# A change to a kernel

A Trainium2 kernel in raw Bass. Each change is traced through the code before it is run; then its result is given, and at the end why.

## The inputs

From the reference program:

~~~python
D_MODEL = 1024
BATCH = 1
SEQ = 256
DEPTH = 2
CHUNK = 64
N_A = DEPTH // 2
N_B = DEPTH - N_A
N_DENSE = (DEPTH + 1) // 2
N_MOE = DEPTH // 2
RET_HEADS = 8
RET_DK = D_MODEL // RET_HEADS
RET_DV = 2 * D_MODEL // RET_HEADS
RET_IN = 2 * RET_HEADS * RET_DK + 2 * RET_HEADS * RET_DV
ROPE_BASE = 10000.0
SB_HEADS = 16
SB_DH = D_MODEL // SB_HEADS
Q_BLOCK = 128
FF_DENSE = 2816
N_EXPERTS = 8
TOP_K = 2
FF_EXPERT = 3584
EPS = 1e-6
kernel_name = "yoco_retention_stickbreaking_moe_adaln"
_drawn_inputs = setup_inputs
def setup_inputs(seed: int = 0) -> dict:
    key = jax.random.key(seed)
    ks = jax.random.split(key, 24)
    D = D_MODEL
    def nrm(k, shape, fan_in, s=1.0):
        return jax.random.normal(k, shape, jnp.float32) * (s * fan_in ** -0.5)
    def gain(k, shape):
        return 1.0 + 0.02 * jax.random.normal(k, shape, jnp.float32)
    x = jax.random.normal(ks[0], (BATCH, SEQ, D), jnp.float32)
    c = jax.random.normal(ks[1], (BATCH, D), jnp.float32)
    offset = jax.random.randint(ks[2], (BATCH, 1), 0, 4096, dtype=jnp.int32)
    positions = offset + jnp.arange(SEQ, dtype=jnp.int32)[None, :]
    return {
        "x": x,
        "c": c,
        "positions": positions,
        "ada_w": nrm(ks[3], (DEPTH, D, 6 * D), D, 0.5),
        "ada_b": 0.02 * jax.random.normal(ks[4], (DEPTH, 6 * D), jnp.float32),
        "norm_mix": gain(ks[5], (DEPTH, D)),
        "norm_ff": gain(ks[6], (DEPTH, D)),
        "ret_w_in": nrm(ks[7], (N_A, D, RET_IN), D),
        "ret_gn": gain(ks[8], (N_A, RET_HEADS * RET_DV)),
        "ret_w_out": nrm(ks[9], (N_A, RET_HEADS * RET_DV, D), RET_HEADS * RET_DV),
        "kv_ada_w": nrm(ks[10], (D, 2 * D), D, 0.5),
        "kv_ada_b": 0.02 * jax.random.normal(ks[11], (2 * D,), jnp.float32),
        "kv_norm": gain(ks[12], (D,)),
        "kv_w": nrm(ks[13], (D, 2 * SB_HEADS * SB_DH), D),
        "sb_w_q": nrm(ks[14], (N_B, D, SB_HEADS * SB_DH), D),
        "sb_w_out": nrm(ks[15], (N_B, SB_HEADS * SB_DH, D), SB_HEADS * SB_DH),
        "ff_w_in": nrm(ks[16], (N_DENSE, D, 2 * FF_DENSE), D),
        "ff_w_out": nrm(ks[17], (N_DENSE, FF_DENSE, D), FF_DENSE),
        "moe_router": nrm(ks[18], (N_MOE, D, N_EXPERTS), D),
        "moe_w_in": nrm(ks[19], (N_MOE, N_EXPERTS, D, 2 * FF_EXPERT), D),
        "moe_w_out": nrm(ks[20], (N_MOE, N_EXPERTS, FF_EXPERT, D), FF_EXPERT),
        "final_norm": gain(ks[21], (D,)),
    }
def setup_inputs(seed=0):
    import zlib
    import numpy as np
    out = dict(_drawn_inputs(seed))
    spreads = {}
    factors = {'norm_mix': 5.543,
     'norm_ff': 4.844,
     'ret_gn': 8.0,
     'kv_ada_b': 6.269,
     'kv_norm': 25.569,
     'final_norm': 7.467}
    for name, (base, spread) in spreads.items():
        noise = np.random.default_rng([zlib.crc32(name.encode()), seed]).standard_normal(out[name].shape)
        drawn = base * np.exp(spread * noise) if base else spread * noise
        out[name] = __import__('jax').numpy.asarray(drawn.astype(out[name].dtype))
    for name, factor in factors.items():
        out[name] = (out[name] * factor).astype(out[name].dtype)
    return out
~~~

## The kernel

This version passes the check below. Parts that the changes do not touch are left out, as marked.

~~~python
from contextlib import ExitStack
import numpy as np
import concourse.bass as bass
from concourse import mybir
P = 128
S = 256
D = 1024
NB = S // P
KC = D // P
TW = 512
RET_HEADS, DK, DV, CHUNK = 8, 128, 256, 64
PAIRS = RET_HEADS // 2
# ... lines 13 to 19 left out
RAW, RING = 6, 3
DMA_SCRATCH = 2048
PAIR_STEPS = 5
HALF = 2048
# ... lines 24 to 69 left out
SH, SC, G = 0, 8, 16
MIX0, FF0, KVM, MIX1, FF1 = 0, 24, 48, 64, 88
V_MIX, V_FF, V_KVN, V_GN, V_C = 112, 128, 144, 152, 168
def trunk(nc, x_d, c_d, pos_d, ada_w, ada_b, norm_mix, norm_ff, ret_w_in, ret_gn, ret_w_out, kv_ada_w,
# ... lines 74 to 79 left out
    with ctx:
        def sb(name, shape, dt=f32):
            return ctx.enter_context(nc.sbuf_tensor(name, shape, dt))
        def sem(name):
            return ctx.enter_context(nc.semaphore(name))
        raw = sb("raw", [P, RAW, HALF])
        w_hi = sb("w_hi", [P, RING, HALF], f32r)
# ... lines 87 to 90 left out
        ada = sb("ada", [P, 2, HALF])
# ... lines 92 to 95 left out
        FA = sb("FA", [P, 9216])
        ident = sb("ident", [P, P])
        ones = sb("ones", [P, P])
        before = sb("before", [P, P])
        after = sb("after", [P, P])
        slot_no = sb("slot_no", [P, P])
        causal = sb("causal", [P, P])
        vec = sb("vec", [P, 176])
        modc = sb("modc", [P, 112])
        cond = sb("cond", [P, KC])
# ... lines 106 to 115 left out
        ps = ctx.enter_context(nc.psum_tensor("ps", [P, 8, 512], f32))
        def fa(off, *shape):
            n = int(np.prod(shape))
            v = FA[:, off:off + n]
            if len(shape) == 1:
                return v
            names = "abcd"[:len(shape)]
            return v.rearrange(f"p ({' '.join(names)}) -> p {' '.join(names)}", **dict(zip(names, shape)))
# ... lines 124 to 136 left out
        PT = fa(6144, 2, 384)
        decay = fa(6912, 2, 384)
        rope_t = fa(7680, 2, 512)
# ... lines 140 to 145 stand in the diff
        h32 = fa(6144, NB, KC, P)
        h32_0 = fa(2048, NB, KC, P)
        def h32_at(q, b):
# ... lines 149 to 159 left out
        ada_flat = ada[:, :, :].rearrange("p a b -> p (a b)")
# ... lines 161 to 164 left out
        def at_buf(c, n):
            if c % 3 == 2:
                src, off = (gate_m, gate_f)[n], 0
            else:
                src, off = FA, 6144 + c % 3 * 1536 + n * 768
            return src[:, off:off + 768].rearrange("p (h t) -> p h t", h=2)
# ... lines 171 to 209 left out
        const_ok = sem("const_ok"); pchain = sem("pchain")
        vecT_done = sem("vecT_done"); vec_ok = sem("vec_ok"); cond_ok = sem("cond_ok")
        w_in = [sem(f"w_in{n}") for n in range(RAW)]
# ... lines 213 to 218 stand in the diff
        ss_ok = sem("ss_ok"); rt_ok = sem("rt_ok"); xn_ok = sem("xn_ok")
        xT_done = sem("xT_done"); h32a_ok = sem("h32a_ok"); h32b_ok = sem("h32b_ok"); h_hi_ok = sem("h_hi_ok"); h_ok = sem("h_ok")
        scol_ok = sem("scol_ok")
# ... lines 222 to 259 left out
        def _(sp):
            def free(c, m=0):
                if c >= RAW:
                    sp.wait_ge(lo_done, before_half(c - RAW + 1, m))
# ... lines 264 to 270 left out
            def load_half(c, m, w, row, col):
                free(c, m)
                sp.dma_start(slot4(c, 0, TW), cols_of(w, row, col, TW)).then_inc(w_in[c % RAW], 32)
            def load_half2(c, m, w, row, col_a, col_b):
                free(c, m)
                for n, col in enumerate((col_a, col_b)):
                    sp.dma_start(slot4(c, n * FW, FW), cols_of(w, row, col, FW)).then_inc(w_in[c % RAW], 16)
            def load_rows(c, m, w, row):
                free(c, m)
                sp.dma_start(raw[:, c % RAW, :].rearrange("p (t n) -> p t n", t=2),
                             w[ds(row, 2 * P), :].rearrange("(t p) n -> p t n", p=P)).then_inc(w_in[c % RAW], 32)
            def load_ada(u, h, k=0):
                t = u if u < 3 else u + 1
                w, t0 = (ada_w[0], 0) if t < 12 else (kv_ada_w, 12) if t < 16 else (ada_w[1], 16)
                if u > 0:
                    sp.wait_ge(ada_step, 8 * (u - 1) + 4 * (h + 1) + 16 * k)
                sp.dma_start(ada[:, h, :].rearrange("p (t n) -> p t n", t=4),
                             cols_of(w, h * 4 * P, k * 2 * TW + (t - t0) * TW, TW)).then_inc(ada_in[h], 16)
            for row, src in ((0, ada_b[0]), (48, kv_ada_b), (64, ada_b[1])):
                n = src.shape[0] // P
                sp.dma_start(rows[row:row + n, 0, :], src.rearrange("(r c) -> r c", c=P)).then_inc(small_in, 16)
            load_ada(0, 0)
            load_ada(0, 1)
            sp.dma_start(x[:, :, :], x_d[0].rearrange("(b p) d -> p b d", p=P)).then_inc(x_in, 16)
            with nc.allow_non_contiguous_dma(reason="256 positions, one per partition"):
                sp.dma_start(pos_i[:, :], pos_d[0].rearrange("(b p) -> p b", p=P)).then_inc(pos_in, 16)
            sp.dma_start(freq, freq_d.to_broadcast([P, DK // 2])).then_inc(pos_in, 16)
            w_r = ret_w_in[0]
            K0, V0, G0 = RET_HEADS * DK, 2 * RET_HEADS * DK, 2 * RET_HEADS * DK + RET_HEADS * DV
            def load_decay(i):
                sp.dma_start(decay, decay_d[ds(i * P, P), :].rearrange("p (h t) -> p h t", h=2)).then_inc(decay_in, 16)
            for h in range(2):
                sp.dma_start(ada_first[:, h, :].rearrange("p (t n) -> p t n", t=4),
                             cols_of(ada_w[0], h * 4 * P, 3 * TW, TW)).then_inc(first_in, 16)
            load_ada(1, 0)
            load_ada(1, 1)
            load_half2(0, 0, w_r, 0, 0, K0)
            load_ada(2, 0)
# ... lines 309 to 315 stand in the diff
                load_ada(3, 0, k)
                load_half2(7, k, w_r, 4 * P, k * 2 * DK + 2 * DK, k * 2 * DK + (2 * DK + K0))
                load_ada(3, 1, k)
                load_half(8, k, w_r, 0, k * 2 * DV + (V0 + 2 * DV))
                sp.wait_ge(ada_step, 26 + 16 * k)
# ... lines 321 to 326 left out
            for m in range(8):
                load_rows(U_OUT + m, 0, ret_w_out[0], m * 2 * P)
                if m == 2:
                    sp.wait_ge(pt_ok, PAIRS - 1)
# ... lines 331 to 357 left out
            with sp.Fori(0, 3) as k:
# ... lines 359 to 382 left out
            def freed(r, p):
                if r < RAW and p == 0:
                    sp.wait_ge(lo_done, before_half(U_MOE + r - RAW + 1))
                    return
                old, turn = (r - RAW) % MOE_U, p - (r < RAW)
                if old in DIRECT_R:
                    sp.wait_ge(raw_gone, gone(old + 1, turn))
                else:
                    sp.wait_ge(lo_done, moe_half(old, turn) + 2)
            def load_ab(n, p, e):
                u = UNIT[n][2]
                for k in range(4):
                    r = max(RAW * n - 2, 0) + k
                    freed(r, p)
                    sp.dma_start(slot4(U_MOE + r, 0, TW), cols_of(w_ab, e * D + k % 2 * 4 * P, k // 2 * FE + u * TW, TW))\
                      .then_inc(w_in[(U_MOE + r) % RAW], 32)
            def load_out(n, p, e):
                u = UNIT[n][2]
                for h in range(2):
                    r = RAW * n + 8 + h if n < UNITS - 1 else MOE_U - 2 + h
                    freed(r, p)
                    sp.dma_start(raw[:, (U_MOE + r) % RAW, :].rearrange("p (t n) -> p t n", t=2),
                                 w_dn[ds(e * FE + (u * TW + h * 2 * P), 2 * P), :].rearrange("(t p) n -> p t n", p=P))\
                      .then_inc(w_in[(U_MOE + r) % RAW], 32)
            def experts(p):
                def expert(n):
                    return sp.value_load(ids[0:1, n:n + 1], min_val=0, max_val=NE - 1)
# ... lines 410 to 412 left out
                for n in range(1, UNITS):
                    is_few, turn, u = UNIT[n]
                    if n == FEW_AT[0]:
                        sp.wait_ge(id_ok, 1)
                    if u == 0 and is_few:
                        few = expert(NF + turn)
                    elif u == 0:
# ... lines 420 to 426 left out
            sp.wait_ge(npass_ok, 1)
            npass = sp.value_load(npass_t[0:1, 0:1], min_val=1, max_val=2)
            with sp.If(npass - 1):
                experts(1)
            sp.dma_start(fnorm, final_norm.rearrange("(a d) -> a d", a=1).to_broadcast([P, D])).then_inc(fnorm_in, 16)
            for b in range(NB):
                sp.wait_ge(o_ok, b + 1)
                sp.dma_start(out_d[0, b * P:(b + 1) * P, :], x[:, b, :]).then_inc(stored, 16)
            sp.wait_ge(stored, NB * 16)
        @block.gpsimd
# ... lines 437 to 442 stand in the diff
            pool.affine_select(out=ident[:, :], in_=ones[:, :], compare_op=ALU.is_equal, fill=0.0, base=0,
                               pattern=[[-1, P]], channel_multiplier=1)
            pool.affine_select(out=before[:, :], in_=ones[:, :], compare_op=ALU.is_gt, fill=0.0, base=0,
                               pattern=[[1, P]], channel_multiplier=-1)
            pool.affine_select(out=after[:, :], in_=ones[:, :], compare_op=ALU.is_gt, fill=0.0, base=0,
                               pattern=[[-1, P]], channel_multiplier=1)
            pool.affine_select(out=causal[:, :], in_=ones[:, :], compare_op=ALU.is_gt, fill=0.0, base=0,
                               pattern=[[1, P]], channel_multiplier=-1).then_inc(const_ok, 1)
            def diagonal(g, dg, col, tiles):
                pool.wait_ge(mod_ok, tiles)
                pool.tensor_tensor(dg, ident[:, :].unsqueeze(1).to_broadcast([P, KC, P]),
                                   modc[:, col:col + KC].unsqueeze(2).to_broadcast([P, KC, P]),
                                   ALU.mult).then_inc(diag_ok, 1)
            def rope(i):
                cs, sn = (t[:, :, :].unsqueeze(2).to_broadcast([P, NB, 4, DK // 2]) for t in (cos, sin))
                src = qk.rearrange("p b (g r f) -> p b g r f", g=4, r=2)
                dst = qkr.rearrange("p b (g r f) -> p b g r f", g=4, r=2)
                t1, t2, o1, o2 = src[:, :, :, 0, :], src[:, :, :, 1, :], dst[:, :, :, 0, :], dst[:, :, :, 1, :]
# ... lines 461 to 469 left out
                pool.tensor_tensor(o2, ta, tb, ALU.add).then_inc(roped, 1)
# ... lines 471 to 477 left out
            diagonal(0, diag0, MIX0 + G, 5)
            diagonal(1, diag1, FF0 + G, 11)
            mask = causal[:, :].unsqueeze(1).unsqueeze(1).to_broadcast([P, 2, 2, P])
            for c in range(KC):
# ... lines 482 to 484 left out
                if c == KC - 1:
                    pool.wait_ge(ada_step, 27 * 8)
# ... lines 487 to 490 left out
        def _(pe):
# ... lines 492 to 497 left out
            def by_rows(c, m, a_hi, a_lo, kc0, blocks, bank0, first, last_one):
                s = c % RING
                for t in range(2):
                    landed(c, m, t)
                    for b in range(blocks):
                        tok = slice(b * P, (b + 1) * P)
                        for n in range(2):
                            cols = slice(t * D + n * TW, t * D + (n + 1) * TW)
                            last = passes(ps[:, bank0 + 2 * b + n, :], a_hi[:, kc0 + t, tok], a_lo[:, kc0 + t, tok],
                                          w_hi[:, s, cols], w_lo[:, s, cols], first and t == 0, last_one and t == 1)
                    last.then_inc(w_used, 1)
            def block_rows(c, a_hi, a_lo, kc0, b, bank0, first, last_one):
                s, tok = c % RING, slice(b * P, (b + 1) * P)
                for t in range(2):
                    if b == 0:
                        landed(c, 0, t)
                    for n in range(2):
                        cols = slice(t * D + n * TW, t * D + (n + 1) * TW)
                        last = passes(ps[:, bank0 + n, :], a_hi[:, kc0 + t, tok], a_lo[:, kc0 + t, tok],
                                      w_hi[:, s, cols], w_lo[:, s, cols], first and t == 0, last_one and t == 1)
# ... lines 518 to 520 left out
            def reduce_ada(u, bank, k=0):
                pe.wait_ge(ada_step, 8 * (u + 1) + 16 * k)
                for c in range(4):
                    last = pe.transpose(ps[:, bank, c * P:(c + 1) * P], acc[:, u % 2, c * P:(c + 1) * P], ident[:, :])
                last.then_inc(acc_red, 1)
# ... lines 526 to 535 left out
            def run_up(bank, a, b, times):
                for _ in range(times):
                    pe.matmul(ps[:, bank, :], a, b, start=True, stop=True)
            def broadcast_gate(g, dg, bank, parts=range(2)):
                pe.wait_ge(diag_ok, g + 1)
                for n in parts:
                    last = pe.matmul(ps[:, bank + n, :], ones[:, :],
                                     dg[:, 4 * n:4 * n + 4, :].rearrange("p c q -> p (c q)"), start=True, stop=True)
                if 1 in parts:
                    last.then_inc(gbc_done, 1)
            pe.wait_ge(const_ok, 1)
# ... lines 547 to 568 stand in the diff
                    for b in range(NB):
                        last = pe.transpose(ps[:, 6 + c // 2, (c % 2) * S + b * P:(c % 2) * S + (b + 1) * P],
                                            gs[:, b, c * P:(c + 1) * P], ident[:, :])
                last.then_inc(outT_done, 1)
            def tile(c, m, banks, halves=range(2)):
                for h in halves:
                    s = (c + h) % RING
                    for t in range(4):
# ... lines 577 to 580 left out
                        for b, bank in enumerate(banks):
                            tok = slice(b * P, (b + 1) * P)
                            last = passes(ps[:, bank, :], hT_hi[:, kc, tok], hT_lo[:, kc, tok],
                                          w_hi[:, s, cols], w_lo[:, s, cols], kc == 0, kc == KC - 1)
                        if t % 2:
                            last.then_inc(w_used, 1)
            def block_half(c, h, b, bank, q):
                s, tok = (c + h) % RING, slice(b * P, (b + 1) * P)
                pe.wait_ge(h_hi_ok, 4 * q + 2 * b + h + 1)
                for t in range(4):
# ... lines 591 to 593 left out
                    pe.matmul(ps[:, bank, :], hT_hi[:, kc, tok], w_hi[:, s, cols], start=kc == 0, stop=False)
                    pe.matmul(ps[:, bank, :], hT_hi[:, kc, tok], w_lo[:, s, cols], start=False, stop=False)
                pe.wait_ge(h_ok, 4 * q + 2 * b + h + 1)
                for t in range(4):
                    kc, cols = 4 * h + t, slice(t * TW, (t + 1) * TW)
                    last = pe.matmul(ps[:, bank, :], hT_lo[:, kc, tok], w_hi[:, s, cols], start=False, stop=kc == KC - 1)
# ... lines 600 to 615 left out
            def pair_of_heads(i, m):
                later = not isinstance(i, int)
                if later:
                    pe.wait_ge(qk_ev, i)
                    pe.wait_ge(mod_ok, 2 * i + 1)
# ... lines 621 to 624 left out
                if later:
                    pe.wait_ge(mod_ok, 2 * i + 2)
                    mix(i - 1)
                    pe.wait_ge(qk_ev, i + 1)
                    reduce_ada(4, 0, m - 1)
# ... lines 630 to 642 left out
                reduce_ada(3, 4, m)
                if later:
                    pe.wait_ge(r32_ok, i)
                else:
                    pe.wait_ge(mod_ok, 3)
# ... lines 648 to 659 left out
            for m in range(1, 5):
# ... lines 661 to 663 left out
                if m == 1:
                    pe.wait_ge(mod_ok, 2 * PAIRS + 2)
                    mix(PAIRS - 1)
                    reduce_ada(10, 6)
                if m == 3:
                    pe.wait_ge(mod_ok, 11)
# ... lines 670 to 685 left out
            def ff_in(c, m, j):
                if isinstance(j, int) and j == 0:
                    pe.wait_ge(mod_ok, 13)
# ... lines 689 to 714 left out
            def ff_two(i, m):
                for o in range(2):
                    c = U_FF + 2 + 3 * o
                    ff_in(c, m, 2 * i + (1 + o))
                    pe.wait_ge(mod_ok, 2 * i + (13 + o))
# ... lines 720 to 728 left out
            pe.wait_ge(mod_ok, 23)
# ... lines 730 to 733 left out
            pe.wait_ge(mod_ok, 24)
# ... lines 735 to 776 left out
            def reduce_last(u):
                pe.wait_ge(ada_step, 8 * (u + 1))
# ... lines 779 to 781 left out
                last.then_inc(acc_red, 1)
            def scores(c):
                pe.wait_ge(kq_ev, 2 + 2 * (c // 4))
                if c == 1:
                    pe.wait_ge(mod_ok, 25)
# ... lines 787 to 919 left out
            pe.matmul(ps[:, 1, 0:8], ones[:, :], sel[:, 1, :], start=False, stop=True).then_inc(cnt_done, 1)
# ... lines 921 to 1191 left out
        def _(act):
            steps = Chain(act, achain)
            def split_quarters(c, m, first, end):
                for n in range(first, end):
# ... lines 1196 to 1200 left out
                    act.activation(w_hi[:, cn % RING, cols], raw[:, cn % RAW, cols], ACT.Copy).then_inc(hi_done, 1)
            def split(c, m=0):
                split_quarters(c, m, 0, 2)
            def root_table():
                act.activation(stat[:, 18:19], eps[:, :], ACT.Sqrt)
# ... lines 1206 to 1219 left out
            def modulate(q, n, b, shift, hT_free, dst=hT_hi):
                act.wait_ge(xT_done, 4 * n + 2 * b + 1)
                act.wait_ge(scol_ok, q + 1)
                if q == 3:
                    act.wait_ge(h_ok, 4 * 2 + 2 * b + 1)
                for c in range(4):
                    ins = act.activation(h32_at(q, b)[:, c, :], ps[:, 2 * b, c * P:(c + 1) * P], ACT.Identity,
                                         bias=modc[:, shift + c:shift + c + 1], scale=scol[:, q, c:c + 1])
                ins.then_inc(h32a_ok, 1)
                for i in range(2):
                    act.wait_ge(h32b_ok if i else h32a_ok, NB * q + b + 1)
                    if hT_free and i == 0 and b == 0:
                        act.wait_ge(w_used, before_half(hT_free))
                    act.activation(dst[:, 4 * i:4 * i + 4, b * P:(b + 1) * P], h32_at(q, b)[:, 4 * i:4 * i + 4, :],
                                   ACT.Copy).then_inc(h_hi_ok, 1)
            def gate_out(g, tile, bank):
                act.wait_ge(gbc_done, g + 1)
                act.activation(tile[:, :].rearrange("p (n q) -> p n q", n=2), ps[:, bank:bank + 2, :],
                               ACT.Copy).then_inc(gbc_ev, 1)
            for row, g, src in ((112, 0, norm_mix.rearrange("l (r c) -> (l r) c", c=P)),
                                (0, 1, norm_ff.rearrange("l (r c) -> (l r) c", c=P)),
                                (16, 1, kv_norm.rearrange("(r c) -> r c", c=P)),
                                (24, 1, ret_gn[0].rearrange("(r c) -> r c", c=P)),
# ... lines 1243 to 1261 stand in the diff
            def pair_of_heads(i, m):
                later = not isinstance(i, int)
                if later:
                    split(2, m)
                split(3, m)
# ... lines 1267 to 1269 left out
                act.activation(qk, ps[:, 0:2, :], ACT.Copy).then_inc(qk_ev, 1)
                split(4, m)
                if later:
                    head_roots(i - 1)
                split(5, m)
# ... lines 1275 to 1277 left out
                act.activation(v_t, ps[:, 2:4, :], ACT.Copy).then_inc(v_ev, 1)
                split(6, m)
# ... lines 1280 to 1284 left out
                act.activation(qkT.rearrange("p (n c) s -> p n (c s)", n=2), ps[:, 4:6, :], ACT.Copy)\
                   .then_inc(qkT_ev, 1)
                split(7, m)
# ... lines 1288 to 1290 left out
                act.activation(gs, ps[:, 2:4, :], ACT.Silu).then_inc(gs_ok, 1)
# ... lines 1292 to 1294 left out
            split(26)
            split(27)
            head_roots(PAIRS - 1)
            split(28)
            split(29)
            high_r(PAIRS - 1)
            gate_out(0, gate_m, 4)
            split(30)
            split(31)
            gate_out(1, gate_f, 6)
            root_table()
# ... lines 1306 to 1308 left out
            modulate(1, 1, 0, FF0 + SH, U_OUT)
            split_quarters(U_FF, 0, 3, 6)
            root_mean_square(1, 1)
            modulate(1, 1, 1, FF0 + SH, 0)
            def ff_act(j, c, m):
# ... lines 1314 to 1317 left out
                act.activation(f_sa, ps[:, bank:bank + 2, 0:FW], ACT.Silu).then_inc(fsa_ok, 1)
            def ff_high(j):
                act.wait_ge(fT_done, j + 1)
                act.activation(fT_hi.rearrange("p c s -> p (c s)"), ps[:, 2, :], ACT.Copy).then_inc(fTh_ok, 1)
# ... lines 1322 to 1333 left out
            root_table()
            root_mean_square(2, 0)
            split_quarters(U_KV, 0, 4, 5)
            modulate(2, 2, 0, KVM + SH, U_KV - 2)
            root_mean_square(2, 1)
            split_quarters(U_KV, 0, 5, 6)
            modulate(2, 2, 1, KVM + SH, 0)
            def kq_out(n):
# ... lines 1342 to 1344 left out
                act.activation(dst.rearrange("p (n c) s -> p n (c s)", n=2), ps[:, bank:bank + 2, :], ACT.Copy,
                               scale=DH ** -0.5 if n % 2 else 1.0).then_inc(kq_ev, 1)
            def values_out(t):
                act.wait_ge(w_used, before_half(U_KV + 10 * t + 2))
                act.activation(v_all[:, :, t * TW:(t + 1) * TW], ps[:, 4:6, :], ACT.Copy).then_inc(kv_ev, 1)
            def decline(c):
# ... lines 1351 to 1357 left out
                act.activation(at_buf(c, 0), at_buf(c, 0), ACT.Ln, bias=ones[:, 0:1]).then_inc(sm_ok, 1)
# ... lines 1359 to 1361 left out
            def high_o(c):
                act.wait_ge(av_done, c + 1)
                act.activation(oT_hi[:, c, :], ps[:, 6 + c % 2, 0:S], ACT.Copy).then_inc(oh_ok, 1)
# ... lines 1365 to 1426 left out
            def raw_out(b):
                act.wait_ge(xr_done, 2 * b + 1)
                act.activation(h32[:, b, 0:4, :].rearrange("p c q -> p (c q)"), ps[:, 6, :],
                               ACT.Copy).then_inc(xra_ok, 1)
            def normed_high(b, n, width):
                cols = slice(n * width, (n + 1) * width)
                act.wait_ge(rr_ok, b + 1)
                act.activation(hk_hi[:, b, cols], x[:, b, cols], ACT.Copy, scale=stat[:, 6 + b:7 + b]).then_inc(hk_hi_ok, 1)
# ... lines 1435 to 1447 left out
            act.activation(h32[:, 1, 4:8, :].rearrange("p c q -> p (c q)"), ps[:, 4, :], ACT.Copy).then_inc(xrb_ok, 1)
# ... lines 1449 to 1453 left out
            def first_rows(p):
                ne = NF * p
                act.wait_ge(gr_done, 2 * p + 1)
                act.activation(ht[:, 0:TW], ps[:, 6, :], ACT.Copy).then_inc(hta_ok, 1)
                for i in range(2):
# ... lines 1459 to 1472 left out
                    act.activation(hg_hi[:, 4 * i:4 * i + 4, :], hg32[:, 4 * i:4 * i + 4, :],
                                   ACT.Copy).then_inc(hgh_ok, 1)
# ... lines 1475 to 1477 left out
            def quarters(r, p, first, end):
                for n in range(first, end):
# ... lines 1480 to 1486 left out
                    act.activation(w_hi[:, ring(rn), cols], raw[:, (U_MOE + rn) % RAW, cols], ACT.Copy).then_inc(hi_done, 1)
            def tile_silu(n, r, p):
                act.wait_ge(w_used, moe_half(r + 2, p))
                act.activation(e_sa, ps[:, 0, :], ACT.Silu).then_inc(esa_ok, 1)
            def tile_high(n, p):
                act.wait_ge(eT_done, UNITS * p + n + 1)
                if n in DIRECT:
                    act.activation(e32.rearrange("p c s -> p (c s)"), ps[:, 2, :], ACT.Copy).then_inc(eTl_ok, 1)
                else:
                    act.activation(eT_hi.rearrange("p c s -> p (c s)"), ps[:, 2, :], ACT.Copy).then_inc(eTh_ok, 1)
            def gathered_out(t, p):
                act.wait_ge(ga_done, (NF - 1) * p + t)
                act.activation(ht.rearrange("p (n q) -> p n q", n=2), ps[:, 2:4, :], ACT.Copy).then_inc(ht_ok, 1)
# ... lines 1500 to 1505 left out
            def gathered_high(ne):
                act.wait_ge(hg32a_ok, ne + 1)
                act.activation(hg_hi[:, 0:4, :], hg32[:, 0:4, :], ACT.Copy).then_inc(hgh_ok, 1)
                act.wait_ge(hg32b_ok, ne + 1)
                act.activation(hg_hi[:, 4:8, :], hg32[:, 4:8, :], ACT.Copy).then_inc(hgh_ok, 1)
            def few_out(p):
                act.wait_ge(f_ga_done, p + 1)
                act.activation(ht.rearrange("p (n q) -> p n q", n=2), ps[:, 2:4, :], ACT.Copy).then_inc(f_ht_ok, 1)
# ... lines 1514 to 1519 left out
            def y_high(gated, count, done):
                act.wait_ge(gated, count)
                act.activation(y_hi, y32, ACT.Copy).then_inc(done, 1)
            def step(n, p):
# ... lines 1524 to 1526 left out
                if few:
                    act.wait_ge(raw_gone, gone(r + 2, p))
                    act.activation(zs[:, 0, :], ps[:, 0, :], ACT.Copy).then_inc(esa_ok, 1)
# ... lines 1530 to 1546 left out
                if few:
                    w = NW * ET * p + (ET * turn + tile_no + 1)
                    act.wait_ge(fg_sum_ok, w)
                    act.activation(fe_sa, fe_g, ACT.Silu).then_inc(fe_sa_ok, 1)
# ... lines 1551 to 1557 left out
                if n in TURN_HOT:
                    act.wait_ge(hotT_done, NF * p + (TURN_HOT[n] + 1))
                    act.activation(hotT, ps[:, 3, 0:S], ACT.Copy).then_inc(hotT_ok, 1)
                if n in TURN_FEW:
                    act.wait_ge(f_hotT_done, NW * p + (TURN_FEW[n] + 1))
                    act.activation(f_hotT, ps[:, 3, 0:S], ACT.Copy).then_inc(f_hotT_ok, 1)
            act.wait_ge(npass_ok, 1)
            npass = act.value_load(npass_t[0:1, 0:1], min_val=1, max_val=2)
            with act.Fori(0, npass) as p:
# ... lines 1567 to 1576 left out
                act.activation(y_hi[:, 0:TW], y32[:, 0:TW], ACT.Copy).then_inc(yh_h, 1)
                act.wait_ge(yg_ok, NF * p + NF)
                act.activation(y_hi[:, TW:D], y32[:, TW:D], ACT.Copy).then_inc(yh_ok, 1)
# ... lines 1580 to 1597 left out
        def _(dve):
            steps = Chain(dve, vchain)
            v = nc.vector
            def split_quarters(c, m, first, end):
                for n in range(first, end):
                    cn, cols = c + n // 2, slice(n % 2 * HALF // 2, (n % 2 + 1) * HALF // 2)
                    dve.wait_ge(hi_done, before_half(cn, m) + (n % 2 + 1))
                    v.tensor_tensor(w_lo[:, cn % RING, cols], raw[:, cn % RAW, cols],
                                    w_hi[:, cn % RING, cols].bitcast(f32), ALU.subtract).then_inc(lo_done, 1)
            def split(c, m=0):
                split_quarters(c, m, 0, 2)
            def ada_steps(u, first, end, k=0):
                a, k8 = acc[:, u % 2, :], 16 * k
                for kc in range(first, end):
                    h, cols = kc // 4, slice(kc % 4 * TW, (kc % 4 + 1) * TW)
                    if kc == 0 and u >= 2:
                        dve.wait_ge(acc_red, u - 1 + 2 * k)
                    if kc % 4 == 0:
                        dve.wait_ge(ada_in[h], 16 * (u + 1) + 32 * k)
                    if kc == 0:
                        ins = v.tensor_scalar(a, ada[:, h, cols], cond[:, 0:1], None, ALU.mult)
                    else:
                        dve.wait_ge(ada_step, 8 * u + kc + k8)
                        ins = v.scalar_tensor_tensor(a, ada[:, h, cols], cond[:, kc:kc + 1], a, ALU.mult, ALU.add)
                    ins.then_inc(ada_step, 1)
            def woven(c, m, quarters, u, chunks, k=0):
                (q0, q1), (s0, s1) = quarters, chunks
                done = s0
                for q in range(q0, q1):
                    split_quarters(c, m, q, q + 1)
                    upto = s0 + (s1 - s0) * (q - q0 + 1) // (q1 - q0)
                    ada_steps(u, done, upto, k)
                    done = upto
            def mod_out(u, bank, k=0):
                t = u if u < 3 else u + 1
                dve.wait_ge(acc_red, u + 1 + 2 * k)
                if u > 0:
                    dve.wait_ge(mod_ok, u + 2 * k)
                steps.link(v.tensor_reduce(tsum[:, :], ps[:, bank, :].rearrange("p (c q) -> p c q", c=4), AX.X, ALU.add))
                col = slice(4 * t, 4 * t + 4) if isinstance(k, int) and k == 0 else ds(8 * k + 4 * t, 4)
                v.tensor_tensor(modc[:, col], tsum[:, :], vec[:, col], ALU.add).then_inc(mod_ok, 1)
            def scale_col(q, at_scale, gain, tiles):
                dve.wait_ge(mod_ok, tiles)
                v.scalar_tensor_tensor(scol[:, q, :], modc[:, at_scale:at_scale + KC], 1.0, vec[:, gain:gain + KC],
                                       ALU.add, ALU.mult).then_inc(scol_ok, 1)
# ... lines 1643 to 1647 left out
            def modulate(q, n, b, shift, dst=hT_lo, hi=hT_hi):
                dve.wait_ge(xT_done, 4 * n + 2 * b + 2)
                dve.wait_ge(scol_ok, q + 1)
                if q == 3:
                    dve.wait_ge(h_ok, 4 * 2 + 2 * b + 2)
                for c in range(4, KC):
                    ins = v.tensor_scalar(h32_at(q, b)[:, c, :], ps[:, 2 * b + 1, (c - 4) * P:(c - 3) * P],
                                          scol[:, q, c:c + 1], modc[:, shift + c:shift + c + 1], ALU.mult, ALU.add)
                ins.then_inc(h32b_ok, 1)
                for i in range(2):
                    dve.wait_ge(h_hi_ok, 4 * q + 2 * b + i + 1)
                    v.tensor_tensor(dst[:, 4 * i:4 * i + 4, b * P:(b + 1) * P], h32_at(q, b)[:, 4 * i:4 * i + 4, :],
                                    hi[:, 4 * i:4 * i + 4, b * P:(b + 1) * P].bitcast(f32),
                                    ALU.subtract).then_inc(h_ok, 1)
            def add_gated(n, b, gate, tmp):
# ... lines 1663 to 1667 left out
                if n == 2 and b == 1:
                    for k in range(2):
                        cols = slice(k * TW, (k + 1) * TW)
                        steps.link(v.tensor_tensor(tmp[:, b, cols], ps[:, 4 - 4 * k + b, :], gate[:, cols], ALU.mult))
                        v.tensor_tensor(x[:, b, cols], x[:, b, cols], tmp[:, b, cols], ALU.add).then_inc(x_ok, 1)
# ... lines 1673 to 1679 left out
                    ins = v.tensor_tensor(t, ps[:, bank:bank + 2, :], gate[:, :].rearrange("p (n q) -> p n q", n=2),
                                          ALU.mult)
                steps.link(ins)
# ... lines 1683 to 1690 stand in the diff
                ins = v.tensor_scalar(ang[:, b, :], freq, stat[:, 8 + b:9 + b], None, ALU.mult)
            steps.link(ins)
            big = 1.5 * 2.0 ** 23
            steps.link(v.tensor_scalar(kk, ang, float(1 / (2 * np.pi)), big, ALU.mult, ALU.add))
# ... lines 1695 to 1698 left out
            steps.link(v.scalar_tensor_tensor(red, kk, -p1, ang, ALU.mult, ALU.add))
            steps.link(v.scalar_tensor_tensor(red, kk, -p2, red, ALU.mult, ALU.add))
            steps.link(v.scalar_tensor_tensor(red, kk, -p3, red, ALU.mult, ALU.add))
            pi = float(np.nextafter(np.float32(np.pi), np.float32(0)))
            steps.link(v.tensor_scalar(red, red, pi, -pi, ALU.min, ALU.max))
            steps.link(v.scalar_tensor_tensor(tmp_r, red, -1.0, red, ALU.mult, ALU.max))
# ... lines 1705 to 1724 stand in the diff
                    col = V_GN + 4 * i + c
                    sc_ap = vec[:, col:col + 1] if isinstance(i, int) else vec[:, ds(4 * i + (V_GN + c), 1)]
                    ins = v.tensor_scalar(r32[:, c, :], ps[:, 6 + c // 2, (c % 2) * S:(c % 2 + 1) * S], sc_ap, None,
# ... lines 1728 to 1763 left out
            def pair_of_heads(i, m):
                later = not isinstance(i, int)
                if later:
# ... lines 1767 to 1770 left out
                    mod_out(4, 0, m - 1)
# ... lines 1772 to 1778 left out
                mod_out(3, 4, m)
# ... lines 1780 to 1788 left out
            mod_out(10, 6)
# ... lines 1790 to 1793 left out
            mod_out(11, 4)
# ... lines 1795 to 1799 left out
            mod_out(12, 5)
            modulate(1, 1, 0, FF0 + SH)
# ... lines 1802 to 1806 left out
            modulate(1, 1, 1, FF0 + SH)
# ... lines 1808 to 1848 left out
            def mod_last(u):
                dve.wait_ge(acc_red, u + 1)
                dve.wait_ge(mod_ok, u)
# ... lines 1852 to 1854 left out
                v.tensor_tensor(modc[:, 4 * u + 4:4 * u + 8], tsum[:, :], vec[:, 4 * u + 4:4 * u + 8],
                                ALU.add).then_inc(mod_ok, 1)
# ... lines 1857 to 1936 left out
            v.tensor_reduce(shw, rsh.rearrange("p k e -> p e k"), AX.X, ALU.add).then_inc(rws_ok, 1)
# ... lines 1938 to 1954 left out
            def choose(b):
# ... lines 1956 to 1967 left out
                v.tensor_tensor(sel[:, b, :], oh1[:, b, :], oh2[:, b, :], ALU.add).then_inc(sel_ok, 1)
# ... lines 1969 to 2005 left out
            v.tensor_scalar(npass_t[:, :], stat[:, 16:17], 1.0, None, ALU.add).then_inc(npass_ok, 1)
            def quarters(r, p, first, end):
                for n in range(first, end):
# ... lines 2009 to 2013 left out
                    v.tensor_tensor(w_lo[:, ring(rn), cols], raw[:, (U_MOE + rn) % RAW, cols],
                                    w_hi[:, ring(rn), cols].bitcast(f32), ALU.subtract).then_inc(lo_done, 1)
# ... lines 2016 to 2034 left out
            def few_product(n, w, p):
                dve.wait_ge(eT_done, UNITS * p + n + 1)
                for bank, out, ok in ((2, fe_g, fg_sum_ok), (3, fe32, fu_sum_ok)):
                    halves = ps[:, bank, :].rearrange("p (c k s) -> p c s k", c=4, k=2)
                    v.tensor_reduce(out, halves, AX.X, ALU.add).then_inc(ok, 1)
# ... lines 2040 to 2042 left out
            def y_gated(bank, ok, r, p):
# ... lines 2044 to 2048 left out
                v.tensor_tensor(y32.rearrange("p (n q) -> p n q", n=2), ps[:, bank:bank + 2, :],
                                gate_f[:, :].rearrange("p (n q) -> p n q", n=2), ALU.mult).then_inc(ok, 1)
            def y_low(high, count, ok):
                dve.wait_ge(high, count)
                v.tensor_tensor(y_lo, y32, y_hi.bitcast(f32), ALU.subtract).then_inc(ok, 1)
            def accumulate(done, count, banks, col, ok):
                for b in range(NB):
                    dve.wait_ge(done, count + (b + 1))
                    xb = x[:, b, :].rearrange("p (n q) -> p n q", n=2)
                    v.scalar_tensor_tensor(xb, ps[:, banks[b]:banks[b] + 2, :], gate_t[:, b, col:col + 1], xb,
                                           ALU.mult, ALU.add).then_inc(ok, 1)
# ... lines 2060 to 2206 left out
            v.tensor_scalar(stat[:, 50:52], stat[:, 20:22], 1.0 / D, EPS, ALU.mult, ALU.add).then_inc(bias_ok, 1)
# ... lines 2208 to 2215 left out
        self.engine, self.semaphore, self.n, self.base, self.kept = engine, semaphore, 0, 0, []
# ... lines 2217 to 2234 left out
    both = np.concatenate([table[:, :P, :], table[:, P:, P:]], axis=2)
# ... lines 2236 to 2253 left out
~~~

## The check

Each version is built for the chip and then run in the instruction-level simulator with its race detector on. The run must end, and the outputs must be finite and agree with the reference within bounds. A version can fail by a data race, a semaphore race, a deadlock, NaN or inf, wrong values, a read of memory that it has not written, or a refusal by the build. The simulator fills memory that was never written with NaN and refuses most reads of bytes that still belong to an earlier tile.

## Change 1, to the kernel above

~~~diff
--- before.py
+++ after.py
@@ -140,6 +140,8 @@
         rT_hi = ra(0, 16, S)
         rT_lo = ra(4096, 16, S)
         ada_first = raw[:, 4:6, :]
+        cond_q = fa(4096, KC, 32)
+        ada_sum = fa(4352, 4, TW)
         diag0, diag1 = fa(1024, KC, P), fa(0, KC, P)
         xn = fa(6144, NB, D)
         xn0 = fa(2048, NB, D)
@@ -213,6 +215,7 @@
         hi_done = sem("hi_done"); lo_done = sem("lo_done"); w_used = sem("w_used")
         ada_in = [sem("ada_in0"), sem("ada_in1")]
         ada_step = sem("ada_step"); first_done = sem("first_done"); first_ok = sem("first_ok"); first_in = sem("first_in")
+        sum_done = sem("sum_done"); sum_ok = sem("sum_ok")
         acc_red = sem("acc_red"); mod_ok = sem("mod_ok")
         vchain = sem("vchain"); achain = sem("achain")
         decay_in = sem("decay_in")
@@ -309,7 +312,7 @@
             load_ada(2, 1)
             load_half2(1, 0, w_r, 4 * P, 0, K0)
             load_tile(2, 0, w_r, 0, V0)
-            sp.wait_ge(first_done, 1)
+            sp.wait_ge(sum_done, 1)
             load_tile(4, 0, w_r, 0, G0)
             with sp.Fori(0, PAIRS - 1) as k:
                 load_half2(6, k, w_r, 0, k * 2 * DK + 2 * DK, k * 2 * DK + (2 * DK + K0))
@@ -437,6 +440,7 @@
         def _(pool):
             steps = Chain(pool, pchain)
             steps.link(pool.memset(ones[:, :], 1.0))
+            pool.memset(cond_q, 0.0)
             pool.memset(eps[:, :], EPS)
             steps.link(pool.iota(slot_no[:, :], pattern=[[1, P]], base=0, channel_multiplier=0,
                                  allow_small_or_imprecise_dtypes=True))
@@ -547,22 +551,39 @@
             pe.wait_ge(small_in, 8 * 16)
             pe.transpose(ps[:, 4, 0:P], rows[:, 0, :], ident[:, :])
             pe.transpose(ps[:, 4, P:P + 48], rows[0:48, 1, :], ident[0:48, 0:48]).then_inc(vecT_done, 1)
-            reduce_ada(0, 6)
+            def first_sums(j, bank):
+                for h in range(2):
+                    if j == 1:
+                        pe.wait_ge(first_in, 32)
+                    else:
+                        pe.wait_ge(ada_in[h], 16 * (j - (j > 1) + 1))
+                    src = ada_first[:, h, :] if j == 1 else ada[:, h, :]
+                    for q in range(4):
+                        last = pe.matmul(ps[32 * q:32 * q + 32, bank, :], cond_q[:, 4 * h + q, :], src[:, q * TW:(q + 1) * TW],
+                                         start=h == 0, stop=h == 1)
+                    if j != 1:
+                        last.then_inc(ada_step, 4)
+                    elif h == 1:
+                        last.then_inc(sum_done, 1)
+            def first_columns(j):
+                pe.wait_ge(sum_ok, j + 1)
+                for c in range(4):
+                    last = pe.matmul(ps[:, 4, S + 4 * j + c:S + 4 * j + c + 1], ada_sum[:, j, c * P:(c + 1) * P], ones[:, 0:1],
+                                     start=True, stop=True)
+                last.then_inc(first_done if j == 1 else acc_red, 1)
+            pe.wait_ge(cond_ok, 1)
+            first_sums(0, 6)
+            first_columns(0)
             transpose_x(0, 0)
             transpose_x(0, 1)
-            pe.wait_ge(cond_ok, 1)
-            pe.wait_ge(first_in, 32)
-            for c in range(4):
-                for kc in range(KC):
-                    cols = slice(kc % 4 * TW + c * P, kc % 4 * TW + (c + 1) * P)
-                    last = pe.matmul(ps[:, 5, c:c + 1], ada_first[:, kc // 4, cols], cond[:, kc:kc + 1],
-                                     start=kc == 0, stop=kc == KC - 1)
-            last.then_inc(first_done, 1)
-            reduce_ada(1, 7)
-            pe.wait_ge(mod_ok, 1)
-            reduce_ada(2, 6)
+            first_sums(1, 5)
+            first_columns(1)
+            first_sums(2, 7)
+            first_columns(2)
+            first_sums(3, 6)
+            first_columns(3)
             pe.wait_ge(hi_done, 1)
-            run_up(4, w_hi[:, 0, 0:P], w_hi[:, 0, 0:TW], 12)
+            run_up(7, w_hi[:, 0, 0:P], w_hi[:, 0, 0:TW], 6)
             def transpose_r(i):
                 pe.wait_ge(r_ok, i + 1)
                 for c in range(4):
@@ -1243,19 +1264,30 @@
                                 (40, 1, c_d[0].rearrange("(r c) -> r c", c=P))):
                 act.dma_start(rows[row:row + src.shape[0], g, :], src).then_inc(small_in, 16)
             act.wait_ge(vec_ok, 1)
+            act.activation(cond_q[:, :, 0], vec[:, V_C:V_C + KC], ACT.Silu).then_inc(cond_ok, 1)
             act.activation(cond[:, :], vec[:, V_C:V_C + KC], ACT.Silu).then_inc(cond_ok, 1)
+            def sums_out(j, bank):
+                if j == 1:
+                    act.wait_ge(sum_done, 1)
+                else:
+                    act.wait_ge(ada_step, 8 * (j - (j > 1) + 1))
+                act.activation(ada_sum[:, j, :], ps[:, bank, :], ACT.Copy).then_inc(sum_ok, 1)
+            root_table()
+            sums_out(0, 6)
             act.wait_ge(x_in, 16)
-            root_table()
             for b in range(NB):
                 root_mean_square(0, b)
+            sums_out(1, 5)
             act.wait_ge(ang_ok, 1)
             act.activation(sin[:, :, :], red, ACT.Sin).then_inc(rt_ok, 1)
             act.activation(cos[:, :, :], tmp_r, ACT.Sin).then_inc(rt_ok, 1)
+            sums_out(2, 7)
             split(0)
+            sums_out(3, 6)
+            modulate(0, 0, 0, MIX0 + SH, 0)
             split(1)
+            modulate(0, 0, 1, MIX0 + SH, 0)
             split(2)
-            for b in range(NB):
-                modulate(0, 0, b, MIX0 + SH, 0)
             def high_r(i):
                 act.wait_ge(r32_ok, i + 1)
                 act.activation(rT_hi[:, ds(i * 4, 4), :], r32, ACT.Copy).then_inc(rTh_ok, 1)
@@ -1683,8 +1715,7 @@
                 v.tensor_tensor(x[:, b, :], x[:, b, :], tmp[:, b, :], ALU.add).then_inc(x_ok, 1)
             dve.wait_ge(vecT_done, 1)
             v.tensor_copy(vec[:, :], ps[:, 4, 0:176]).then_inc(vec_ok, 1)
-            dve.wait_ge(cond_ok, 1)
-            ada_steps(0, 0, 8)
+            dve.wait_ge(cond_ok, 2)
             dve.wait_ge(pos_in, 32)
             steps.link(v.tensor_copy(stat[:, 8:10], pos_i[:, :]))
             for b in range(NB):
@@ -1705,20 +1736,25 @@
             v.tensor_scalar(tmp_r, tmp_r, -1.0, float(np.pi / 2), ALU.mult, ALU.add).then_inc(ang_ok, 1)
             for b in range(NB):
                 normed(0, b)
-            ada_steps(1, 0, 8)
-            mod_out(0, 6)
-            ada_steps(2, 0, 8)
-            mod_out(1, 7)
-            dve.wait_ge(first_done, 1)
-            v.tensor_tensor(modc[:, 12:16], ps[:, 5, 0:4], vec[:, 12:16], ALU.add).then_inc(first_ok, 1)
-            mod_out(2, 6)
+            def first_out(j, t, ok):
+                if j == 1:
+                    dve.wait_ge(first_done, 1)
+                else:
+                    dve.wait_ge(acc_red, j - (j > 1) + 1)
+                v.tensor_tensor(modc[:, 4 * t:4 * t + 4], ps[:, 4, S + 4 * j:S + 4 * j + 4], vec[:, 4 * t:4 * t + 4],
+                                ALU.add).then_inc(ok, 1)
+            first_out(0, 0, mod_ok)
+            first_out(1, 3, first_ok)
+            first_out(2, 1, mod_ok)
+            split(0)
+            first_out(3, 2, mod_ok)
             dve.wait_ge(first_ok, 1)
             scale_col(0, MIX0 + SC, V_MIX, 3)
-            split(0)
             modulate(0, 0, 0, MIX0 + SH)
             split(1)
             modulate(0, 0, 1, MIX0 + SH)
             split(2)
+            dve.wait_ge(ada_step, 3 * 8)
             def low_r(i):
                 dve.wait_ge(outT_done, i + 1)
                 for c in range(4):
~~~

### Trace

**Step 1. Hunks in order.**
- SBUF views: `cond_q = fa(4096, KC, 32)` covers FA columns 4096..4351. `ada_sum = fa(4352, 4, TW)` covers 4352..6399.
- Semaphores `sum_done` and `sum_ok` are added.
- SP: `load_tile(4, ...)` now waits on `sum_done` instead of `first_done`.
- Pool: `pool.memset(cond_q, 0.0)`.
- PE: `first_sums` and `first_columns` replace three `reduce_ada` calls and the bank 5 columns. They touch banks 4, 5, 6, 7 and `ada_step`, `sum_done`, `acc_red`, `first_done`. `run_up` moves from bank 4 to bank 7.
- ACT: a second Silu into `cond_q`, `sums_out`, and interleaved `split` and `modulate`.
- DVE: `ada_steps` 0 to 2 and `mod_out` 0 to 2 leave. `first_out` and a closing wait on `ada_step` arrive.

**Step 2. Who fills `cond_q` before PE reads it?** Pool zeroes all 256 columns, and ACT writes column 0 of each group of 32. The chain is the memset, `const_ok` on the last Pool `affine_select`, the PE vec transposes, `vecT_done`, the DVE copy with `vec_ok`, then ACT's Silu. Each Pool core finishes its share of one instruction before starting the next, and the signalling instruction completes only when all cores are done, so the memset precedes the Silu. PE then waits `cond_ok` 1, which is the `cond_q` write. DVE waits `cond_ok` 2, which covers `cond`. Every byte is written.

**Step 3. Do the sums give the right numbers?** For h=0, q=3, `cond_q[:, 3, :]` is [128, 32], `src[:, 1536:2048]` is [128, 512], and the output is partitions 96..127 of one bank. The weight for `kc = 4h+q` meets the column block `kc % 4 = q`. Row 32q gets the partial and the other 31 rows get zeros. `start` at h=0 clears bits in its own quadrant only, by the Trainium skill's PSUM page, so four open groups on four quadrants do not disturb each other. h=1 accumulates. ACT copies all 128 written partitions. Then `ada_sum[:, j, c*P:(c+1)*P]` against `ones[:, 0:1]` adds the four partials into column 256+4j+c. The value is right. Output starts 0, 32, 64 and 96 are legal column tiles, 512 fp32 is one bank, and N=1 was used before.

**Step 4. Does j map to the right tile?** j=0 uses u=0 and t=0; j=1 uses `ada_first`, t=3; j=2 uses u=1, t=1; j=3 uses u=2, t=2. The `ada_in` waits are 16, 32 and 48. The four `first_out` calls write `modc` 0..3, 12..15, 4..7 and 8..11. `scale_col` reads 8..15 after `mod_ok` 3 and `first_ok` 1. This agrees.

**Step 5. Do the semaphore counts survive?** PE raises `ada_step` to 4, 8, 12, 16, 20, 24. `load_ada(1, h)` waits 4 and 8, `load_ada(2, h)` waits 12 and 16, and `load_ada(3, h, 0)` waits 20 and 24. Each value means PE has finished that half of `ada`. DVE's `dve.wait_ge(ada_step, 3 * 8)` puts its first increment after PE's last one, so increments do not mix. `acc_red` goes 1, 2, 3 and `first_out` waits 1, 2, 3. `mod_ok` reaches 3, as `mod_out(3, 4, m)` needs. The increment of 4 on a matmul is unusual, since compute semaphores are described with steps of 1. No printed line refuses it, so it stays a small doubt.

**Step 6. Is there a waiting cycle?** PE after `first_columns(0)` needs normed x, hence ACT's roots. ACT reaches them after `sums_out(0)`, which needs only `ada_step` 8. `first_sums(1)` needs `first_in`, issued before `load_ada(1, 0)`. `sums_out(1)` follows the roots, `sums_out(2)` needs 16, and `split(0)` needs a load issued before `load_ada(2, 0)`. `first_sums(3)` needs loads released by 12 and 16. DVE's `split(0)` follows ACT's, and `first_out(3)` needs `sum_ok` 4, which ACT gives before `modulate`. ACT and DVE then both run modulate b=0, split 1, modulate b=1, split 2. No cycle appears.

**Step 7. Are banks 5, 6 and 7 safe?** `first_sums(3, 6)` overwrites bank 6 after PE waited `sum_ok` 1. `run_up(7, ...)` comes after `first_columns(2)` waited `sum_ok` 3, so ACT has left bank 7. Bank 5 is read before `sum_ok` 2. These close on `pe.wait_ge(sum_ok, j + 1)`.

**Step 8. Is SBUF reuse safe?** `load_tile(4)` overwrites `ada_first` after `sum_done`, attached to the last matmul of h=1; matmuls finish in order. `ada_sum[3]` reaches 6399 and shares 6144..6399 with `PT` and `xn`, whose printed uses lie later, behind `h_ok`. `xn0` ends at 4095. The views on lines 124 to 136 and 171 to 209 are left out, so overlap with the rope temporaries is not decided.

**Step 9. Is bank 4 guarded as well as 5, 6 and 7 are?** The first write is ordered: `first_columns(0)` follows `vec_ok` through `cond_ok`, so the copy of `ps[:, 4, 0:176]` is over.

The next pair is different. DVE `first_out(0)` waits `acc_red` 1 and reads `ps[:, 4, 256:260]` on all partitions. PE `first_columns(1)` writes `ps[:, 4, 260:264]` on all partitions. PE's waits before that write are x's transposes, `first_in` 32 and `sum_ok` 2. The transposes can be released by `normed(0, 1)`, and `first_out(0)` stands after it on DVE. ACT's `sums_out(1)` waits only `sum_done`. Nothing printed makes PE wait for `first_out(0)`.

The same gap repeats. `first_out(1)` reads 260..263 while `first_columns(2)` needs only `sum_ok` 3. `first_out(2)` reads 264..267 while `first_columns(3)` needs only `sum_ok` 4, and ACT's `split(0)` ahead of that waits on no DVE read. The removed `pe.wait_ge(mod_ok, 1)` was the one PE wait on DVE's output reads here.

**Step 10. How serious is the gap?** The bytes are disjoint and `start=True` clears bits, not data, so values stay right in the absence of a collision. The Trainium skill's PSUM page, however, says a TensorE write and a VectorE read in one bank and quadrant collide even at disjoint columns, and asks for guarding by bank and quadrant. In likely timing, eight fp32 matmuls and an ACT copy separate the two, so an overlap need not occur; a detector that looks for ordering would still see none.

**Step 11. Forecast.** Arithmetic, counts, progress and the other banks close. The open fault is bank 4: DVE's `first_out(j)` read against PE's `first_columns(j + 1)` write, first met with j=0 and ordered by no printed wait. It outranks the increment of 4 and the unseen views. The forecast is a PSUM bank conflict, with real doubt because the bytes differ and the timing is apart.

Verdict before the run: it fails with a data race (chance of passing: 46 in 100).

### Result

The version failed with a data race.

~~~text
PsumBankConflict: PSUM bank conflict (core 0): PE WRITE(ps) and the earlier DVE READ(ps) both use PSUM bank 4, partitions 0-31, and nothing orders them: the earlier instruction is DVE instruction #17 and engine PE is only synchronized with DVE instructions through #16.
Prior Instruction I-16241 : DVE TensorTensor wait:S[acc_red]>=1 out=[dt.float32@modc_set:[[112, 128], [1, 4]]] in=[dt.float32@ps_set+2304:[[4096, 128], [1, 4]], dt.float32@vec_set:[[176, 128], [1, 4]]] op=AluOpType.add  update:S[mod_ok]++1
Current Instruction I-4888 :  PE Matmult wait:S[sum_ok]>=2 out=[dt.float32@ps_set+2308:[[4096, 128], [1, 1]]] in=[dt.float32@ones_set:[[128, 128], [1, 1]], dt.float32@FA_set+4864:[[9216, 128], [1, 128]]] start_tensor_calc=True stop_tensor_calc=True tile_size=(128, 128) tile_position=(0, 0) 
~~~

## Trying a fix

Step 9 found this. DVE #17 is `first_out(0)`, reading bank 4 from byte 2304 (column 256 on); PE's write at byte 2308 is column 260, in `first_columns(1)`. The same gap follows for j=2 and j=3, so each of the three calls needs a wait on the previous read.

~~~diff
--- before.py
+++ after.py
@@ -568,4 +568,8 @@
             def first_columns(j):
                 pe.wait_ge(sum_ok, j + 1)
+                if j == 2:
+                    pe.wait_ge(first_ok, 1)
+                elif j > 0:
+                    pe.wait_ge(mod_ok, (j + 1) // 2)
                 for c in range(4):
                     last = pe.matmul(ps[:, 4, S + 4 * j + c:S + 4 * j + c + 1], ada_sum[:, j, c * P:(c + 1) * P], ones[:, 0:1],
~~~

The waits are `mod_ok` 1, `first_ok` 1 and `mod_ok` 2 for j=1, 2, 3, each set by the preceding `first_out`. No cycle arises: `first_out(2)` stands before DVE's `split(0)`, and `first_out(0)` needs only roots and `normed`. Later `mod_ok` increments follow these waits through `acc_red`. The next PE use of bank 4 likely lies behind `h_ok`. Unprinted FA views remain the main risk of a hidden second fault. Chance of passing: 80 in 100.

The patched version passed the check.

The run bears out the three waits together; none was tested alone, nor was the patched version run on a chip. The patch cures the fault and keeps the change whole. It gives up the overlap of each columns matmul with DVE's earlier read; putting each result into its already copied sum bank is another place to mend, but `first_sums(3, 6)` and `run_up(7, ...)` write banks 6 and 7 again, so they would then have to be ordered after DVE's reads there or moved to another bank. "byte 2304" and "byte 2308" are false: both are fp32 element offsets. `first_out(0)` also needs `acc_red` 1, and the DVE waits ahead of it such as `pos_in` 32, despite "only". That the next PE use of bank 4 lies behind `h_ok` rests on left-out lines.

## Why change 1 failed

The rule is in the message and in the Trainium skill's PSUM page: guard by bank and quadrant, not address.

In the passing kernel these results lay in banks 6, 7 and 5, and `pe.wait_ge(mod_ok, 1)` guarded bank 6 before `reduce_ada(2, 6)`.

On a chip, a simultaneous PE write and VectorE read in one bank and quadrant raises an error and can return wrong data, by that page. Whether these two ever overlap is not run; eight matmuls and an ACT copy make it unlikely.

The trace in hindsight. Step 9 decided it, with the exact pair and the missing wait.

One statement there is incomplete, though it holds for the waits inside `first_columns`: "`first_columns(2)` needs only `sum_ok` 3", and likewise "only `sum_ok` 4". PE also passes `ada_in[h]` at 32 and at 48 first. Neither involves a DVE read, so the finding stands.

Step 9's claim that `split(0)` "waits on no DVE read" rested on left-out lines, as did step 8's "behind `h_ok`" and the rope views. Step 8's "printed uses" is false: the printed code defines `PT` and `xn` but shows no use of either.

The patched version keeps `then_inc(ada_step, 4)` and the FA layout, so in the simulator step 5's doubt and step 8's overlap are settled. The later pairs of step 9 stay in bank 4 there, now ordered by `first_ok` 1 and `mod_ok` 2.

To carry over. When small PSUM results are packed into one bank, check that any two accesses by different engines to the same bank and quadrant are ordered, reads and writes alike and even at disjoint columns. Here that means each later TensorE write after the earlier VectorE read. Check also which wait left with the removed code.
